# A change to a kernel

A Trainium2 kernel in raw Bass. Each change is traced through the code before it is run; then its result is given, and at the end why.

## The inputs

From the reference program:

~~~python
D_MODEL = 1024
BATCH = 1
SEQ = 256
DEPTH = 1
GRID_W = 64
CTX_LEN = 256
HEAD_DIM = 128
N_Q_HEADS = 8
N_KV_HEADS = 2
Q_PER_KV = N_Q_HEADS // N_KV_HEADS
Q_BLOCK = 128
ROPE_THETA = 10000.0
GLA_HEADS = 4
GLA_DK = D_MODEL // (2 * GLA_HEADS)
GLA_DV = D_MODEL // GLA_HEADS
GLA_GATE_RANK = 16
GLA_GATE_NORM = 16.0
GLA_CHUNK = 64
D_FF = 4 * D_MODEL
EPS = 1e-6
IN_SIZES = (
    N_KV_HEADS * HEAD_DIM,
    N_KV_HEADS * HEAD_DIM,
    GLA_HEADS * GLA_DK,
    GLA_HEADS * GLA_DV,
    GLA_GATE_RANK,
    GLA_GATE_RANK,
    N_Q_HEADS * HEAD_DIM,
    GLA_HEADS * GLA_DK,
    GLA_HEADS * GLA_DV,
    D_MODEL,
    D_MODEL,
)
N_CTX_GROUPS = 6
D_IN = int(sum(IN_SIZES))
IN_OFFSETS = tuple(int(o) for o in np.cumsum(IN_SIZES)[:-1])
CTX_COLS = int(sum(IN_SIZES[:N_CTX_GROUPS]))
N_MIXERS = 2
MLSTM_HEADS = 4
MLSTM_DK = 128
MLSTM_DV = D_MODEL // MLSTM_HEADS
MLSTM_CHUNK = 128
QK_WIDTH = MLSTM_HEADS * MLSTM_DK
V_WIDTH = MLSTM_HEADS * MLSTM_DV
PLE_DIM = 256
def setup_inputs(seed=0):
    out = dict(first_inputs(seed))
    for name, value in second_inputs(seed + 1).items():
        if name != "x":
            out[name + "_2"] = value
    return out
def setup_inputs(seed=0):
    import zlib
    import numpy as np
    out = dict(_drawn_inputs(seed))
    spreads = {}
    factors = {'norm1': 8.0,
     'q_norm': 39.29,
     'k_norm': 37.984,
     'b_gk_fwd': 8.0,
     'w_gk_bwd': 2.804,
     'b_gk_bwd': 8.0,
     'gla_norm': 22.524,
     'norm2': 17.589,
     'norm_ple_2': 200.0,
     'ple_gate_b_2': 200.0,
     'norm_mix_2': 44.96,
     'norm_mlp_2': 8.0,
     'mlstm_head_norm_2': 64.0,
     'p_2': 8.0,
     'mlstm_b_gates_2': 4.643,
     'ple_w_2': 8.0,
     'ple_gate_w_2': 8.0}
    for name, (base, spread) in spreads.items():
        noise = np.random.default_rng([zlib.crc32(name.encode()), seed]).standard_normal(out[name].shape)
        drawn = base * np.exp(spread * noise) if base else spread * noise
        out[name] = jnp.asarray(drawn.astype(out[name].dtype))
    for name, factor in factors.items():
        out[name] = (out[name] * factor).astype(out[name].dtype)
    return out
~~~

## The kernel

This version passes the check below. Parts that the changes do not touch are left out, as marked.

~~~python
from contextlib import ExitStack
import concourse.bass as bass
from concourse import mybir
import numpy as np
F32 = mybir.dt.float32
F32R = mybir.dt.float32r
U8 = mybir.dt.uint8
I32 = mybir.dt.int32
NO_SIGN = 0x7FFFFFFF
ALU = mybir.AluOpType
ACT = mybir.ActivationFunctionType
AX = mybir.AxisListType.X
P = 128
D = 1024
KC = D // P
T = 256
TT = T // P
NC = 512
RAW = 4
EPS = 1e-6
HD = 128
QH, KVH = 8, 2
GH = 4
# ... lines 24 to 28 left out
LEVELS = [128, 64, 32, 16, 8, 4, 2, 1]
# ... lines 30 to 49 left out
SPLIT_AT = {n: i for i, n in enumerate(SPLIT)}
SUNIT_AT = {n: sum(UNITS_OF[m] for m in SPLIT[:i]) for i, n in enumerate(SPLIT)}
# ... lines 52 to 65 left out
        return [("p", (t, j)) for j in range(2) for t in range(2)]
    return [("a", 0), ("a", 1)]
N_ATT = QH * TT
N_LVL = len(LEVELS)
# ... lines 70 to 75 stand in the diff
    _n[_k] += 1
    PUT_AT[_i] = (_k, _n[_k])
LATER = ("evac", "round", "cut", "att", "level", "gate", "log_decay", "decay", "gout", "gevac", "merge", "gstate", "mhead",
         "mgates")
# ... lines 80 to 83 left out
class Plan:
# ... lines 85 to 92 left out
    def woven(self, n, side=(), ada=None):
# ... lines 94 to 97 left out
        after = SPLIT[SPLIT_AT[n] + 1]
        done = 0
        for i, (g, q) in enumerate(parts):
# ... lines 101 to 119 left out
    def tile(self, n, between=(), last=False):
        groups = len(group_kinds(n))
        for g in range(groups):
# ... lines 123 to 133 left out
            for i, step in enumerate(steps):
# ... lines 135 to 139 left out
                    kind = late[0][0]
                    self.steps.append(late.pop(0))
                    if kind == "round" and late and late[0][0] == "cut":
                        self.steps.append(late.pop(0))
# ... lines 144 to 150 stand in the diff
        out.append(("level", s))
        if e == 2 and h + 1 < GH:
            out.append(("gate", h + 1))
        if e == 5 and h + 1 < GH:
            out.append(("log_decay", h + 1))
        if e == 0 and h > 0:
# ... lines 157 to 162 stand in the diff
    m = lambda h, i: ("merge", "gla", h, i)
    out = [("gout", 0), ("gevac", 0), m(0, 1), m(0, 2)]
    for h in range(1, GH):
        out += [("gout", h), ("gevac", h), m(h - 1, 3), m(h, 1), m(h - 1, 4), m(h, 2)]
# ... lines 167 to 169 left out
def mixer1_plan():
    strip = lambda *units: [("strip", u) for u in units]
    mm = lambda n, g, q, b: [("mm", n, g, 2 * q + b)]
    both = lambda n, g, q: mm(n, g, q, 0) + mm(n, g, q, 1)
# ... lines 174 to 196 left out
    p.woven("gv0", [[step, ("ada", 6, at[i])] if i in at else step for i, step in enumerate(lv[a:b])])
    at = {7: 2, 9: 3}
    p.woven("gv1", [[step, ("ada", 6, at[i])] if i in at else step for i, step in enumerate(lv[b:c])])
# ... lines 200 to 223 left out
    last = lambda j, t: ("last", "a", j, t)
# ... lines 225 to 265 left out
GROUP_AT = {k: i for i, k in enumerate(ORDER)}
# ... lines 267 to 278 left out
UNIT = {u: i for i, u in enumerate(CUTS)}
_first = [s[1:] for s in PLAN1 if s[0] == "round"][0:8]
HI_AT = {(n, j): _first.index((n, j)) if n in ("gk", "gq") else SUNIT_AT[n] + j for n in SPLIT for j in range(UNITS_OF[n])}
UNIT_AT = {n: UNIT[n, 0] for n, j in CUTS}
N_UNITS = len(CUTS)
TURNS = ["n0", "n1", "n2", "n3", "n4", "n5"]
TURN_AT = {n: i for i, n in enumerate(TURNS)}
# ... lines 286 to 288 left out
BLOCK_AT = {k: i for i, k in enumerate(BLOCKS)}
# ... lines 290 to 295 left out
STAT_AT = {n: i for i, n in enumerate(["n0", "n1", "k", "q"] + HEADS_OF["gla"] + ["n2", "n3", "mix0", "mix1"]
# ... lines 297 to 299 left out
SQ_AT = {n: i for i, n in enumerate(["n0", "n1", "n2", "n3", "n4", "n5"])}
# ... lines 301 to 314 left out
def build(nc, a, out):
    with ExitStack() as ctx:
        def sb(name, shape, dt=F32):
            return ctx.enter_context(nc.sbuf_tensor(name, shape, dt))
        def sem(name):
            return ctx.enter_context(nc.semaphore(name))
        raw = sb("raw", [P, RAW, 2, NC])
        w_hi = sb("w_hi", [P, 2, 8, NC], F32R)
        w_lo = sb("w_lo", [P, 2, 8, NC], F32R)
        act_hi = sb("act_hi", [P, KC, 2 * T], F32R)
        act_lo = sb("act_lo", [P, KC, 2 * T], F32R)
        small_hi = sb("small_hi", [P, 512], F32R)
        small_lo = sb("small_lo", [P, 768], F32R)
        pick = sb("pick", [P, 16])
        pick_r = sb("pick_r", [P, GH], F32R)
        small = sb("small", [P, 512])
        res = sb("res", [P, TT, D])
        arena = sb("arena", [P, 16, 1024])
        with nc.sbuf_tensor("gate_r", [P, 3 * NC], F32R) as gate_r:
            gate_w, gate_x = gate_r[0:GATE_K, 0:2 * NC], gate_r[0:GATE_K, 2 * NC:3 * NC]
        rows = sb("rows", [P, 2, D])
        cols = sb("cols", [P, N_COLS])
        mods = sb("mods", [P, 48, 2])
        gains = sb("gains", [P, 3, KC])
        rope = sb("rope", [P, TT, 2, HD])
        consts = sb("consts", [P, 6, P])
# ... lines 341 to 346 stand in the diff
        silu_c = sb("silu_c", [P, KC, 2])
        silu_e = sb("silu_e", [P, KC, 2])
        silu_m = small[:, 0:256].rearrange("p (k v) -> p k v", k=KC)
        psum = [ctx.enter_context(nc.psum_tensor(f"bank{i}", [P, NC], F32)) for i in range(8)]
        ident, u_strict, l_strict, u_incl, l_incl, ones = (consts[:, i, :] for i in range(6))
        tri_pair = consts[:, 3:5, :]
        def slots(first, n=1):
            return arena[:, first:first + n, :].rearrange("p s n -> p (s n)")
        def tiles2(first):
            return slots(first, 2).rearrange("p (t n) -> p t n", t=2)
# ... lines 357 to 362 left out
        gk_x = slots(5).rearrange("p (h t) -> p h t", h=GH)
        gq_x = slots(6).rearrange("p (h t) -> p h t", h=GH)
# ... lines 365 to 375 left out
        gx_b = [slots(12)[:, 0:512].rearrange("p (d t) -> p d t", d=2),
                slots(15)[:, 512:1024].rearrange("p (d t) -> p d t", d=2)]
        gx_l = slots(15)[:, 0:512].rearrange("p (d t) -> p d t", d=2)
# ... lines 379 to 385 stand in the diff
        tmp = slots(0).rearrange("p (b n) -> p b n", b=2)
        hid_r = slots(0).rearrange("p (b n) -> p b n", b=2)
        hid_h = slots(1).rearrange("p (b n) -> p b n", b=2)
# ... lines 389 to 417 left out
        q_scale = mg[:, 0:2, :]
        mg_l = mg[:, 2:4, :]
        mg_f = mg[:, 4:6, :]
# ... lines 421 to 428 stand in the diff
            step = T + w if m == 0 else w - T
            return bass.AP(d.tensor, d.offset + m * T, [d.ap[0], [2 * w, T // (2 * w)], [step, 2], [1, w]])
        def early_unit(p):
# ... lines 432 to 439 left out
        def qk_target(n):
            return k_t[:, n, :] if n < 2 else q_t[:, 2 * n - 4:2 * n - 2, :].rearrange("p h t -> p (h t)")
        def keys_queries(h):
# ... lines 443 to 450 stand in the diff
        ada_in = [sem(f"ada_in{p}") for p in range(EARLY_UNITS)]
        strips_done = sem("strips_done")
        unit_cut = sem("unit_cut")
        hi_done = sem("hi_done")
        masks_ready = sem("masks_ready")
# ... lines 456 to 485 left out
        lv_arg, lv_exp, lv_z, lv_mm, lv_put, lv_copied = (
            sem(n) for n in ("lv_arg", "lv_exp", "lv_z", "lv_mm", "lv_put", "lv_copied"))
        gout_done, gout_evac = sem("gout_done"), sem("gout_evac")
        gx_full = sem("gx_full")
# ... lines 490 to 508 left out
        block = ctx.enter_context(nc.Block())
        def wait_cut(eng, u):
            eng.wait_ge(unit_cut, u + 1)
# ... lines 512 to 517 stand in the diff
        def gain_shift(name):
            return {"n0": (gains[:, 0], mods[:, 0:KC, 0]), "n1": (gains[:, 1], mods[:, 0:KC, 1]),
                    "n2": (gains[:, 2], mods[:, 24:32, 0])}[name]
        def wait_landed(eng, round_, slot):
            eng.wait_ge(raw_in[slot], 16 * round_ + 16)
        def wait_used(eng, n):
            if n[1] == "u":
                eng.wait_ge(hid_done, UP0[n[0]] + 2 * int(n[2:]) + 2)
            elif n[1] == "d":
                eng.wait_ge(down_done, (FF_STEPS - 1) * "ab".index(n[0]) + int(n[2:]) + 1)
            else:
                last = len(group_kinds(n)) - 1
                eng.wait_ge(group_done, GROUP_AT[n, last] + 1)
        @block.sync
        def _(sp):
# ... lines 533 to 565 left out
            first = 2 * RAW
            rounds = (N_UNITS - first) // RAW
            with sp.Fori(0, rounds) as i:
                for s in range(RAW):
                    wait_cut(sp, RAW * i + (first - RAW + s))
                    sp.dma_start(raw[:, s], stream[RAW * i + (first + s)]).then_inc(raw_in[s], 16)
            for u in range(first + rounds * RAW, N_UNITS):
# ... lines 573 to 578 left out
        @block.gpsimd
        def _(pool):
            def cuts(tiles):
                for n in tiles:
                    if CUTS[UNIT_AT[n] - 1][0] not in POOL_CUTS:
                        wait_cut(pool, UNIT_AT[n] - 1)
                    for j in range(UNITS_OF[n]):
                        u, at = UNIT_AT[n] + j, slice(2 * j, 2 * j + 2)
# ... lines 587 to 594 left out
            for target, name in ((rope[:, :, :, :], "rope"), (mask_in, "lvl_mask")):
# ... lines 596 to 607 left out
            for name in ROOT_ON_POOL:
                pool.wait_ge(var_ready, STAT_AT[name] + 1)
                pool.tensor_tensor(stat[:, 6, 0:TT], stat[:, 5, 0:TT], root.broadcast_to([P, TT]),
# ... lines 611 to 622 left out
        @block.tensor
        def _(pe):
            def product(o, w, x, x_cols, n_cols, start, stop, feature_major=False, shared=False):
# ... lines 626 to 628 left out
                for m, (xs, ws) in enumerate(pairs):
# ... lines 630 to 633 left out
            def keep_awake(bank, n, columns=NC):
                moving = consts[:, 0:4, :].rearrange("p m n -> p (m n)")[:, 0:columns]
                for _ in range(n):
                    pe.matmul(bank[:, 0:columns], ident, moving, start=True, stop=True)
# ... lines 638 to 645 left out
            def mm(n, g, q):
# ... lines 647 to 684 left out
                elif kind == "p":
                    t, j = which
                    wait_cut(pe, UNIT[n, j])
                    for k in range(2):
                        w = (pw_w[0][j][:, 2 * k:2 * k + 2], pw_w[1][j][:, 2 * k:2 * k + 2])
                        x = [v[:, k, t * P:(t + 1) * P] for v in p_cut]
                        for m, (xs, ws) in enumerate(((x[1], w[0]), (x[0], w[0]), (x[0], w[1]))):
                            last = pe.matmul(o[:, :].rearrange("p (a n) -> p a n", a=2), xs, ws,
                                             start=(k == 0 and m == 0), stop=(k == 1 and m == 2))
                elif (n, g) == LAST_GROUP:
# ... lines 695 to 697 left out
                    for k in range(4 * (q % 2), 4 * (q % 2) + 4):
                        last = product(o[:, 0:hi - lo], chunk(n, k), acts(k),
                                       slice(base + which * P, base + which * P + P), slice(lo, hi), k == 0, k == KC - 1)
                    if q == 1:
                        last.then_inc(group_done, 1)
                elif kind == "a":
                    for k in (2 * q, 2 * q + 1):
# ... lines 705 to 708 left out
                        last = product(o[:, :], chunk(n, k), acts(k), slice(base + which * P, base + which * P + P),
                                       slice(0, NC), k == 0, k == KC - 1)
                elif n in ("gk", "gq", "mq"):
                    pairs = pieces(n, g) // 2
                    b = q % 2
                    for k in range(KC // pairs * (q // 2), KC // pairs * (q // 2 + 1)):
# ... lines 715 to 717 left out
                        last = product(o[:, b * T:(b + 1) * T], chunk(n, k), acts(k), slice(base, base + T),
                                       slice(c, c + P), k == 0 and b == 0, k == KC - 1, feature_major=True, shared=True)
                else:
                    b = q // 2
                    c = (2 * which + b) * P
                    for k in range(4 * (q % 2), 4 * (q % 2) + 4):
                        if g == 0 and b == 0 and k % 2 == 0:
                            wait_chunks(k)
                        last = product(o[:, b * T:(b + 1) * T], chunk(n, k), acts(k), slice(base, base + T),
                                       slice(c, c + P), k == 0, k == KC - 1, feature_major=True)
# ... lines 728 to 764 left out
            def qk_turn(part):
# ... lines 766 to 768 left out
                for n, bank in QK_BLOCKS[part]:
                    if n >= 4:
                        pe.wait_ge(qkt_act, n - 3)
                    for m in range(4):
# ... lines 773 to 777 left out
                        last = pe.transpose(psum[bank][:, m * P:(m + 1) * P], source, ident)
# ... lines 779 to 836 left out
            def gla_context_gate(h):
                if h == 0:
                    pe.wait_ge(lv_put, PUT_AT[N_ITEMS - 1][1])
# ... lines 840 to 847 left out
            def gla_gate(h):
# ... lines 849 to 851 left out
                    pe.wait_ge(gx_g, h)
                for d in range(2):
                    last = pe.matmul(psum[7][:, d * T:(d + 1) * T], gate_w[:, d * 512 + h * P:d * 512 + h * P + P],
# ... lines 855 to 880 stand in the diff
                            first = t * P + (64 * (1 - p // 2) if e == 2 else 32 * (p ^ 1) if e == 3 else 32 * p)
                            last = pe.matmul(o[32 * p:32 * p + 32, t * n_cols:(t + 1) * n_cols],
                                             keys[:, t * P + 32 * p:t * P + 32 * p + 32], queries[:, first:first + n_cols],
                                             start=True, stop=True, skip_group_check=True)
                last.then_inc(lv_mm, 1)
            def gla_out(h):
# ... lines 887 to 891 left out
                pe.wait_ge(gx_full, h + 1)
                for t in range(2):
                    o = psum[7][:, t * DV:(t + 1) * DV]
                    s = slice(t * P, (t + 1) * P)
                    for j in range(2):
                        pe.matmul(o, gx_s[h][:, SCORE_BLOCK[j, t], :], gv[:, j, h * DV:(h + 1) * DV],
# ... lines 898 to 900 left out
                    for d in range(2):
                        last = pe.matmul(o, keys_queries(h)[:, d, s], state_of(h)[:, d, :], start=False, stop=(d == 1))
                last.then_inc(gout_done, 1)
            def merge(name, h, part):
# ... lines 905 to 908 left out
                bank = psum[6 if name == "gla" else 6 + h % 2]
# ... lines 910 to 913 left out
                for t in range(TT):
                    for k in range(2):
                        last = pe.transpose(bank[:, (2 * t + k) * P:(2 * t + k + 1) * P],
                                            head_of(name, h)[:, t, k * P:(k + 1) * P], ident)
                last.then_inc(head_turned, 1)
            def first_up(tag, name):
# ... lines 920 to 925 left out
                for half in range(2):
                    pe.wait_ge(turn_done, 4 * i + 2 + 2 * half)
                    for g in range(2):
                        for b in range(2):
                            col = (2 * g + b) * P
                            for k in range(4 * half, 4 * half + 4):
                                if g == 0 and b == 0 and k % 2 == 0:
                                    wait_cut(pe, UNIT[tag + "u0", k // 2])
                                last = product(psum[4 + g][:, b * T:(b + 1) * T],
                                               (w_hi[:, ts, k], w_lo[:, ts, k]), acts(k), slice(0, T),
                                               slice(col, col + P), k == 0 and b == 0, k == KC - 1, feature_major=True,
# ... lines 937 to 941 left out
            def up(tag, i, c):
                first = UNIT_AT[tag + "u1"] - 8
                ts = SPLIT_AT[tag + "u1"] % 2
                for g in range(2):
                    if not (isinstance(i, int) and i < 2):
                        pe.wait_ge(relu_done, 2 * i + (UP0[tag] + g - 3))
                    for b in range(2):
                        col = (2 * g + b) * P
                        for k in range(KC):
                            if g == 0 and b == 0 and k % 2 == 0:
                                wait_cut(pe, 8 * i + (first + k // 2))
                            last = product(psum[4 + 2 * c + g][:, b * T:(b + 1) * T],
                                           (w_hi[:, ts, k], w_lo[:, ts, k]), acts(k), slice(0, T),
                                           slice(col, col + P), k == 0, k == KC - 1, feature_major=True)
                    last.then_inc(hid_done, 1)
            def down(tag, i, c, first=False):
                u0 = UNIT_AT[tag + "d0"]
                ts = SPLIT_AT[tag + "d0"] % 2
                if first and tag == "a":
                    pe.wait_ge(evac_act, EVAC["ada10", 0][1])
                pe.wait_ge(hlo_done, 2 * i + (UP0[tag] + 2))
                for j in range(2):
                    for u in range(2):
                        wait_cut(pe, 8 * i + (u0 + 2 * j + u))
                    for t in range(TT):
                        for k in range(4):
                            last = product(psum[2 * t + j][:, :], (w_hi[:, ts, 4 * j + k], w_lo[:, ts, 4 * j + k]),
                                           (act_hi[:, 4 * c + k], act_lo[:, 4 * c + k]),
                                           slice(T + t * P, T + t * P + P), slice(0, NC), first and k == 0, False)
                last.then_inc(down_done, 1)
            def last_down(tag, j, t):
# ... lines 973 to 978 left out
                for k in range(4):
                    last = product(psum[2 * t + j][:, :], (w_hi[:, ts, 4 * j + k], w_lo[:, ts, 4 * j + k]),
                                   (act_hi[:, 4 + k], act_lo[:, 4 + k]),
                                   slice(T + t * P, T + t * P + P), slice(0, NC), False, k == 3)
                last.then_inc(acc_done, 1)
            def mlp(tag, name):
                first_up(tag, name)
                up(tag, 1, 1)
                down(tag, 0, 0, first=True)
# ... lines 988 to 994 left out
            def m_gates(part):
# ... lines 996 to 1009 left out
                elif part == 1:
                    pe.wait_ge(mg_ls, 1)
                    for d, tri, summed in ((0, u_incl, 1), (1, l_incl, 0)):
                        o = psum[5][:, 4 * d:4 * d + 16].rearrange("p (t f) -> p t f", t=TT)[:, :, 0:4]
                        f = slice(8 * d + 4, 8 * d + 8)
# ... lines 1015 to 1032 left out
            def m_head(part, h):
                if part == "a":
# ... lines 1035 to 1045 left out
                    head = pick_r[0:32 + GH, h:h + 1].broadcast_to([32 + GH, P])
# ... lines 1047 to 1052 left out
                elif part == "c":
# ... lines 1054 to 1062 left out
                    for (d, t), parts in terms.items():
                        c0, o = (0, 0) if t == 0 else (P, DV + 1)
                        for n, (j, c) in enumerate(parts):
# ... lines 1066 to 1069 left out
                    for (d, t), parts in terms.items():
                        if t == 0:
                            continue
                        for n, (j, c) in enumerate(parts):
# ... lines 1074 to 1076 left out
            def strip(p):
                part, unit = p % 4, early_unit(p).rearrange("p (k n) -> p k n", k=4)
                half = slice(T * (part % 2), T * (part % 2) + T)
# ... lines 1080 to 1145 left out
        @block.scalar
        def _(act):
# ... lines 1148 to 1168 left out
            def evac(n, g):
                kind, which = group_kinds(n)[g]
                e, _ = EVAC[n, g]
                if n in ("pg0", "pg1"):
                    i = OUT_PIECES.index((which, int(n[2])))
                    for p, (lo, hi) in enumerate(OUT_HALVES[i]):
# ... lines 1175 to 1184 left out
                bank = psum[GROUP_AT[n, g] % 4]
                pair_view = bank[:, :].rearrange("p (b t) -> p b t", b=2)
                act.wait_ge(group_done, GROUP_AT[n, g] + 1)
                scale = 1.0
                i = bank[:, :]
# ... lines 1190 to 1194 left out
                elif n in ("gk", "gq", "mq", "mk"):
                    o = {"gk": gk_x, "gq": gq_x, "mq": mq_t, "mk": mk_t}[n][:, 2 * which:2 * which + 2, :]
                    i = pair_view
                    scale = QK_SCALE if n == "gq" else 1.0
                elif n in ("gv0", "gv1"):
                    if (n, g) == ("gv0", 0):
                        act.wait_ge(masks_ready, 1)
# ... lines 1202 to 1213 left out
                else:
# ... lines 1215 to 1218 left out
                    if n[:2] == "mv":
                        h = 2 * int(n[2])
                        o, i = mv[:, which, h:h + 2, 0:DV], bank[:, :].rearrange("p (h e) -> p h e", h=2)
# ... lines 1222 to 1224 left out
            def square_sum(name, source, tiles=range(TT)):
# ... lines 1226 to 1228 left out
                for n, (t, j) in enumerate(PIECES):
                    if t not in tiles:
                        continue
# ... lines 1232 to 1245 left out
            def guess(name, n, at=0):
                if name in ROOT_ON_POOL:
                    return
                s = slice(at, at + n)
# ... lines 1250 to 1333 left out
                log1p_exp(gx_l.rearrange("p d t -> p (d t)"), psum[7][:, :], gx_ln, h)
            def gla_keep(h):
                act.wait_ge(lv_arg, (h + 1) * N_LVL)
# ... lines 1337 to 1344 stand in the diff
                elif e == 2:
                    for a_, b_ in ((0, 64), (64, 0)):
                        rows_ = slice(a_, a_ + 64)
                        ins = act.activation(to[rows_, 0:2, b_:b_ + 64], blocks(rows_, 64), ACT.Copy)
                else:
                    for p in range(4):
                        rows_, c0 = slice(32 * p, 32 * p + 32), 32 * (p ^ 1)
# ... lines 1352 to 1368 stand in the diff
            def gla_expand(h):
                wait_put(act, (h + 1) * PER_HEAD - 1)
                for p in range(4):
                    rows_ = slice(32 * p, 32 * p + 32)
                    ins = act.activation(gx_s[h][rows_, 0:2, rows_], gx_c[rows_, h % 2], ACT.Copy)
                ins.then_inc(gx_full, 1)
# ... lines 1375 to 1483 left out
            for step in PLAN1 + [("mlp", "a")] + PLAN2 + [("mlp", "b")] + PLAN3:
# ... lines 1485 to 1544 left out
                elif kind == "rope":
                    if step[1] == "q" and step[2] % 2 == 0:
# ... lines 1547 to 1550 left out
                        for t in range(TT):
                            half = slice(j * NC, (j + 1) * NC)
# ... lines 1553 to 1555 left out
                elif kind == "qkturn":
                    if step[1] == 0:
                        act.wait_ge(gx_qin, GH)
                    for n, bank in QK_BLOCKS[step[1]]:
                        if n < 5:
                            act.wait_ge(qkt_done, n + 1)
                            act.activation(qk_target(n), psum[bank][:, :], ACT.Copy).then_inc(qkt_act, 1)
# ... lines 1563 to 1605 left out
        @block.vector
        def _(dve):
# ... lines 1608 to 1614 left out
            def split_unit(n, j):
                t, u = SPLIT_AT[n], UNIT[n, j]
                s = slice(2 * j, 2 * j + 2)
# ... lines 1618 to 1626 left out
            def ada(tile, j):
# ... lines 1628 to 1632 left out
                for k in range(2):
                    w, c = raw[:, u % RAW, k, :], silu_c[:, 2 * j + k, 0:1]
                    if j == 0 and k == 0:
                        chain(dve.tensor_scalar(ada_sum, w, c, None, ALU.mult))
                        continue
# ... lines 1638 to 1692 left out
            def norm_quarter(b):
                t, half = b % TT, slice(b // TT * NC, (b // TT + 1) * NC)
                dve.tensor_scalar(x_norm2[:, t, half], res[:, t, half], stat[:, 6, t:t + 1], None,
                                  ALU.mult).then_inc(norm_ready, 1)
            def turn(name, quarters=range(4)):
# ... lines 1698 to 1704 left out
                def lo(b):
                    dve.wait_ge(turn_hi, BLOCK_AT[name, b] + 1)
                    c = half + (b % TT) * P
                    s = slice(4 * (b // TT), 4 * (b // TT) + 4)
                    lo_part(act_lo[:, s, c:c + P], y[:, b], act_hi[:, s, c:c + P]).then_inc(turn_done, 1)
                for b in quarters:
                    if name in SHIFTED and b % 2 == 1:
                        continue
# ... lines 1713 to 1720 left out
                    else:
                        s = slice(4 * (b // TT), 4 * (b // TT) + 4)
                        src = psum[4 + b][:, :].rearrange("p (k t) -> p k t", k=4)
                        ins = dve.tensor_tensor(y[:, b], src, gain[:, s].unsqueeze(2).broadcast_to([P, 4, P]), ALU.mult)
# ... lines 1725 to 1737 left out
            def evac(n, g):
# ... lines 1739 to 1742 left out
                bank = psum[GROUP_AT[n, g] % 4]
                pair_view = bank[:, :].rearrange("p (b t) -> p b t", b=2)
                dve.wait_ge(group_done, GROUP_AT[n, g] + 1)
                if kind == "lr":
                    dve.wait_ge(lr_copied, 1)
                    dve.tensor_tensor(lr_sum, bank[0:2 * RANK, :], lr_b, ALU.add).then_inc(evac_dve, 1)
                elif kind == "fin":
                    c, s = 4 * int(n[3:]), stat[:, 7, 0:4]
                    chain(dve.tensor_reduce(s, bank[:, :].rearrange("p (b k) -> p b k", b=4), AX, ALU.add))
                    dve.tensor_tensor(mods[:, c:c + 4, 0], s, cols[:, C_ADA + c:C_ADA + c + 4],
                                      ALU.add).then_inc(evac_dve, 1)
                elif n[:3] == "wba":
                    dve.wait_ge(sig_ready, SIGMOIDS.index("ga" + n[3]) + 1)
                    gate = ga_half[int(n[3])][:, which, :]
                    dve.tensor_tensor(gate, bank[:, :], gate, ALU.mult).then_inc(evac_dve, 1)
                elif n[:3] == "wbg":
# ... lines 1759 to 1763 left out
                    dve.tensor_tensor(y, bank[:, :], y, ALU.mult).then_inc(evac_dve, 1)
                    dve.wait_ge(evac_dve, count)
                    dve.tensor_tensor(y, y, ga_half[j][:, which, :], ALU.add).then_inc(y_ready, 1)
                elif n[:2] == "wo":
                    half = slice(int(n[2]) * NC, (int(n[2]) + 1) * NC)
                    dve.tensor_tensor(tmp[:, which], bank[:, :], rows[:, 0, half], ALU.mult).then_inc(evac_dve, 1)
# ... lines 1770 to 1772 left out
                elif n[:3] == "wmo":
                    half = slice(int(n[3]) * NC, (int(n[3]) + 1) * NC)
                    dve.tensor_tensor(res[:, which, half], res[:, which, half], bank[:, :],
# ... lines 1776 to 1778 left out
                else:
                    j = int(n[2])
                    half, i = slice(j * NC, (j + 1) * NC), OUT_PIECES.index((which, j))
# ... lines 1782 to 1784 left out
                    for p, (lo, hi) in enumerate(OUT_HALVES[i]):
                        source = bank[:, lo:hi]
# ... lines 1787 to 1794 left out
            def gated(i, p=0):
                t, j = OUT_PIECES[i]
                lo, hi = OUT_HALVES[i][p]
                part, e_ = slice(j * NC + lo, j * NC + hi), pg_e[:, i % 2, lo:hi]
# ... lines 1799 to 1806 left out
            def rope_keys(part):
# ... lines 1808 to 1811 left out
                g = qk_row[:, 1, :].unsqueeze(1).broadcast_to([P, KVH, HD])
# ... lines 1813 to 1821 left out
                for t in ((0,), (1,), (2, 3))[part - 2]:
                    x = heads[t]
                    r = stat[:, 6, t * KVH:(t + 1) * KVH].unsqueeze(2).broadcast_to([P, KVH, HD])
                    chain(dve.tensor_tensor(x, x, r, ALU.mult))
                    ins = dve.tensor_tensor(x, x, g, ALU.mult)
                    if t >= TT:
                        continue
                    chain(ins)
                    cos = rope[:, t, 0, :].unsqueeze(1).broadcast_to([P, KVH, HD])
# ... lines 1831 to 1833 left out
                    for s in range(2):
                        w = sin[:, :, s, :].unsqueeze(1).broadcast_to([P, KVH, 2, HD // 4])
# ... lines 1836 to 1842 left out
            def rope_queries(part):
                j = part // 2
                half = slice(j * NC, (j + 1) * NC)
                split = lambda v: v.rearrange("p (h d) -> p h d", h=QH // 2)
                halves = lambda v: v.rearrange("p h (x s f) -> p h x s f", x=2, s=2)
                if part % 2 == 0:
                    if j == 0:
                        gain = qk_row[:, 0, :].rearrange("p (x s f) -> p x s f", x=2, s=2)
                        ins = dve.tensor_tensor(rope[:, :, 0, :], rope[:, :, 0, :],
                                                qk_row[:, 0, :].unsqueeze(1).broadcast_to([P, TT, HD]), ALU.mult)
# ... lines 1853 to 1865 left out
                for t in range(TT):
                    x = split(q_in[:, t, half])
                    a_, b_ = (split(slots(i)[:, half]) for i in (14, 15))
                    cos = rope[:, t, 0, :].unsqueeze(1).broadcast_to([P, QH // 2, HD])
                    sin = rope[:, t, 1, :].rearrange("p (x s f) -> p x s f", x=2, s=2)
                    dve.tensor_tensor(a_, x, cos, ALU.mult)
                    for s in range(2):
                        w = sin[:, :, s, :].unsqueeze(1).broadcast_to([P, QH // 2, 2, HD // 4])
# ... lines 1874 to 1901 left out
            def gla_state(j):
                h = j - 1
                if 0 <= h < GH:
                    dve.wait_ge(gs_exp, h + 1)
                    keys = gk_ctx[:, :, h * HD:(h + 1) * HD].unsqueeze(2).broadcast_to([P, 2, 2, HD])
                    dve.tensor_tensor(gs_b, gs_b, keys, ALU.mult).then_inc(gs_kd, 1)
# ... lines 1908 to 1922 left out
                dve.tensor_tensor_scan(b[:, 1, ::-1], gx_l[:, 1, ::-1], gx_l[:, 1, ::-1], 0.0, ALU.add,
                                       ALU.bypass).then_inc(gx_scan, 1)
            def gla_queries(h):
# ... lines 1926 to 1955 stand in the diff
                    k = n // PER_HEAD * N_LVL + e - 1
                    w = LEVELS[e - 1]
                    if e == 1:
                        dve.wait_ge(gx_scan, n // PER_HEAD + 1)
# ... lines 1960 to 1962 left out
                    b = gx_b[n // PER_HEAD % 2]
                    dve.tensor_tensor(o, b.rearrange("p d (n t) -> p d n t", t=2 * w), level_start(b, w),
                                      ALU.subtract).then_inc(lv_arg, 1)
                n = s
                if n < N_ITEMS and n % PER_HEAD > 0:
# ... lines 1968 to 1974 stand in the diff
                if part == 1:
                    dve.wait_ge(gout_evac, h + 1)
                    rstd_start(TT, DV)
                elif part == 2:
# ... lines 1979 to 1982 left out
                    gate, first = {"gla": (go_x, 0), "mix": (mo, 2 * h)}[name]
# ... lines 1984 to 1986 left out
                    for t in range(TT):
                        r = stat[:, 6, first + t:first + t + 1]
# ... lines 1989 to 1991 left out
                elif part == 4:
                    dve.wait_ge(head_turned, n + 1)
                    first = {"gla": C_GLA, "mix": C_HEAD}[name] + 2 * h
                    gain = cols[:, first:first + 2].unsqueeze(1).unsqueeze(3).broadcast_to([P, TT, 2, P])
                    bank = psum[6 if name == "gla" else 6 + h % 2]
                    dve.tensor_tensor(x.rearrange("p t (k i) -> p t k i", k=2),
                                      bank[:, :].rearrange("p (t k i) -> p t k i", t=TT, k=2), gain,
# ... lines 1999 to 2004 left out
            def cut_step(tag, up_, i):
                n = tag + ("u2" if up_ else "d1")
                for j in range(4):
                    s = slice(2 * j, 2 * j + 2)
# ... lines 2009 to 2011 left out
            def hidden(tag, i, c):
# ... lines 2013 to 2015 left out
                for g in range(2):
                    dve.wait_ge(hsq_done, 2 * i + (UP0[tag] + g + 1))
                    dve.wait_ge(hhi_done, 2 * i + (UP0[tag] + g + 1))
                    s = slice(4 * c + 2 * g, 4 * c + 2 * g + 2)
# ... lines 2020 to 2052 left out
            def last_down(tag, j, t):
                half = slice(j * NC, (j + 1) * NC)
# ... lines 2055 to 2115 left out
            def m_head(part, h):
# ... lines 2117 to 2129 left out
                elif part == "b":
                    dve.wait_ge(mh_exp, h + 1)
                    diag = m_d.rearrange("p j (b c) -> p j b c", c=P)[:, :, 0:3:2, :]
                    chain(dve.tensor_tensor(diag, diag, tri_pair.unsqueeze(1).broadcast_to([P, 2, 2, P]), ALU.mult))
# ... lines 2134 to 2140 left out
                elif part == "d":
# ... lines 2142 to 2154 left out
                    for t, lo, hi, bank, c in spans(0):
                        ins = dve.tensor_scalar(m_h[:, t, h * DV + lo:h * DV + hi], bank[:, c:c + hi - lo],
                                                stat[:, 0, 2 * t:2 * t + 1], None, ALU.mult)
                    chain(ins)
                    for t, lo, hi, bank, c in spans(1):
                        o = m_h[:, t, h * DV + lo:h * DV + hi]
                        ins = dve.scalar_tensor_tensor(out=o, in0=bank[:, c:c + hi - lo],
# ... lines 2162 to 2164 left out
            for step in PLAN1 + [("mlp", "a")] + PLAN2 + [("mlp", "b")] + PLAN3:
# ... lines 2166 to 2185 left out
                elif kind == "prepare":
# ... lines 2187 to 2194 left out
                    low = slice(4 * RANK, GATE_K)
# ... lines 2196 to 2198 left out
                    dve.tensor_reduce(diag_block[:, :], ident.rearrange("p (b i) -> p i b", b=4), AX, ALU.add)
                    dve.tensor_copy(lvl_mask[:, :, :], mask_in).then_inc(masks_ready, 1)
                elif kind == "mods":
                    q = step[1]
                    at = slice(2 * q, 2 * q + 2)
# ... lines 2204 to 2210 left out
                    dve.tensor_tensor(mods[:, 0:16, :].rearrange("p (a c) v -> p a c v", a=2)[:, :, at, :], sums,
                                      bias.unsqueeze(3).broadcast_to([P, 2, 2, 2]), ALU.add).then_inc(mods_ready, 1)
# ... lines 2213 to 2250 left out
                elif kind == "qkturn":
                    for n, bank in QK_BLOCKS[step[1]]:
                        if n == 5:
                            dve.wait_ge(qkt_done, n + 1)
                            dve.tensor_copy(qk_target(n), psum[bank][:, :]).then_inc(qkt_dve, 1)
                elif kind == "att":
                    attention(step[1])
                elif kind == "yturn":
                    j, t = step[1] // TT, step[1] % TT
                    dve.wait_ge(y_hi, step[1] + 1)
                    s = slice(4 * j, 4 * j + 4), slice(t * P, (t + 1) * P)
# ... lines 2262 to 2272 left out
                elif kind == "queries":
# ... lines 2274 to 2287 left out
def shape_constants():
# ... lines 2289 to 2291 left out
    masks = np.zeros((P, N_LVL - 3, 32), np.float32)
    for n, w in enumerate(LEVELS[3:]):
# ... lines 2294 to 2302 left out
    return {"consts": consts, "lvl_mask": masks, "rope": np.ascontiguousarray(rope),
# ... lines 2304 to 2325 left out
        elif n in single:
            parts[n] = tile(single[n][0], 0, single[n][1])
        elif stem in down:
# ... lines 2329 to 2355 left out
           "p_t": inp["p_2"][0, 0].T.reshape(2, P, T).transpose(1, 0, 2).reshape(P, 2 * T),
           "norm_final": inp["norm_final_2"], "ple_b": inp["ple_gate_b_2"][0]}
    return {n: np.ascontiguousarray(v) for n, v in out.items()}
def kernel(**inputs):
# ... lines 2360 to 2366 stand in the diff
    r = run_bass_kernel_spmd(nc, [{"in_" + n: v for n, v in data.items()}], core_ids=[0])
    return r.results[0]["out_0"]
~~~

## The check

Each version is built for the chip and then run in the instruction-level simulator with its race detector on. The run must end, and the outputs must be finite and agree with the reference within bounds. A version can fail by a data race, a semaphore race, a deadlock, NaN or inf, wrong values, a read of memory that it has not written, or a refusal by the build. The simulator fills memory that was never written with NaN and refuses most reads of bytes that still belong to an earlier tile.

## Change 1, to the kernel above

~~~diff
--- before.py
+++ after.py
@@ -70,6 +70,9 @@
 PER_HEAD = N_LVL + 1
 N_ITEMS = GH * PER_HEAD
 COPIED = (1, 2, 3)
+BATCHES = ((1, 0, 2, 3, 4), (5, 6, 7, 8))
+BATCH_OF = {e: i for i, b in enumerate(BATCHES) for e in b}
+LEVEL_AT = {1: (4, 0), 2: (4, 256), 3: (4, 384), 0: (5, 0), 4: (5, 64), 5: (6, 0), 6: (6, 64), 7: (6, 128), 8: (6, 192)}
 PUT_AT, _n = {}, {True: 0, False: 0}
 for _i in range(N_ITEMS):
     _k = _i % PER_HEAD in COPIED
@@ -144,7 +147,7 @@
             self.steps += late
 def level_steps():
     out = []
-    for s in range(N_ITEMS + 3):
+    for s in range(N_ITEMS + 6):
         h, e = s // PER_HEAD, s % PER_HEAD
         if e == 0 and h < GH:
             out.append(("decay", h))
@@ -157,6 +160,7 @@
             out.append(("keep", h - 1))
         if e == 2 and h > 0:
             out.append(("queries", h - 1))
+        if e == 5 and h > 0:
             out.append(("expand", h - 1))
     return out
 def out_steps():
@@ -341,6 +345,7 @@
         lvl_mask = sb("lvl_mask", [P, N_LVL - 3, 32], U8)
         diag_block = sb("diag_block", [P, 32])
         gx_c = sb("gx_c", [P, 2, 2, 32])
+        gx_more = sb("gx_more", [P, N_LVL - 3, 2 * T])
         stat = sb("stat", [P, 8, 16])
         mg = sb("mg", [P, 10, 16])
         gate_row = sb("gate_row", [P, 16])
@@ -379,7 +384,8 @@
         gx_s = [res[:, :, :].rearrange("p t n -> p (t n)")[:, h * 512:(h + 1) * 512].rearrange("p (b i) -> p b i", b=4)
                 for h in range(GH)]
         gx_z = [v.rearrange("p (m t) -> p m t", m=2) for v in (slots(13)[:, 512:1024], slots(9)[:, 0:512],
-                                                               slots(9)[:, 512:1024])]
+                                                               slots(9)[:, 512:1024],
+                                                               *(gx_more[:, i, :] for i in range(N_LVL - 3)))]
         gx_d = [slots(12)[:, 512:1024], slots(13)[:, 0:512]]
         gg_x = tiles2(14)
         mask_in = slots(0)[:, 0:(N_LVL - 3) * 32].rearrange("p (e i) -> p e i", e=N_LVL - 3)
@@ -421,8 +427,6 @@
         mg_b, mg_u, mg_e = (mg[:, i, :].rearrange("p (t d h) -> p t d h", t=2, d=2) for i in (6, 7, 9))
         SCORE_BLOCK = {(0, 0): 0, (1, 1): 1, (0, 1): 2, (1, 0): 3}
         turn_y = slots(12, 2).rearrange("p (b k t) -> p b k t", b=4, t=P)
-        def level_item(k):
-            return k // N_LVL * PER_HEAD + k % N_LVL + 1
         def level_start(b, w):
             return bass.AP(b.tensor, b.offset + w - 1, [b.ap[0], [T + 1, 2], [2 * w, T // (2 * w)], [0, 2 * w]])
         def crossed(d, m, w):
@@ -443,8 +447,9 @@
             return arena[:, 5:7, h * T:(h + 1) * T]
         def state_of(h):
             return gv[:, 2:4, h * DV:(h + 1) * DV]
-        def level_bank(n):
-            return psum[4 + n % 3][:, 0:T]
+        def level_out(n):
+            bank, first = LEVEL_AT[n % PER_HEAD]
+            return psum[bank][:, first:min(first + T, NC)]
         def head_of(name, h):
             return {"gla": gla_o, "mix": m_h}[name][:, :, h * DV:(h + 1) * DV]
         raw_in = [sem(f"raw_in{i}") for i in range(RAW)]
@@ -512,6 +517,8 @@
         def wait_block(eng, name, b):
             e, count = Y_AT[name, b]
             eng.wait_ge(turn_y_act if e else turn_y_dve, count)
+        def wait_level(eng, n):
+            eng.wait_ge(lv_mm, len(BATCHES) * (n // PER_HEAD) + BATCH_OF[n % PER_HEAD] + 1)
         def wait_put(eng, n):
             copied, count = PUT_AT[n]
             eng.wait_ge(lv_copied if copied else lv_put, count)
@@ -855,26 +862,29 @@
                                      gate_x[:, 0:T], start=True, stop=True)
                 last.then_inc(gx_mm, 1)
             def gla_level(s):
-                n = s - 1
-                if not 0 <= n < N_ITEMS:
-                    return
-                h, e = n // PER_HEAD, n % PER_HEAD
-                if n == 0:
+                h, e = s // PER_HEAD, s % PER_HEAD
+                if e == 5 and h < GH:
+                    level_batch(h, 0)
+                elif e == 0 and h > 0:
+                    level_batch(h - 1, 1)
+            def level_batch(h, batch):
+                if h == 0 and batch == 0:
                     pe.wait_ge(evac_act, EVAC["gq", 1][1])
-                if n >= 3:
-                    wait_put(pe, n - 3)
-                o = level_bank(n)
+                if h > 0:
+                    for e in BATCHES[batch]:
+                        wait_put(pe, (h - 1) * PER_HEAD + e)
+                pe.wait_ge(lv_z, h * N_LVL + max(BATCHES[batch]))
                 tile = [slice(0, P), slice(P, T)]
-                if e == 0:
-                    keys, queries = gk_x[:, h], gq_x[:, h]
-                else:
-                    k = h * N_LVL + e - 1
-                    pe.wait_ge(lv_z, k + 1)
-                    keys, queries = gx_z[k % 3][:, 0], gx_z[k % 3][:, 1]
-                if e == 1:
-                    for t in range(2):
-                        last = pe.matmul(o[:, tile[t]], keys[:, tile[t]], queries[:, tile[1 - t]], start=True, stop=True)
-                else:
+                for e in BATCHES[batch]:
+                    o = level_out(e)
+                    if e == 0:
+                        keys, queries = gk_x[:, h], gq_x[:, h]
+                    else:
+                        keys, queries = gx_z[e - 1][:, 0], gx_z[e - 1][:, 1]
+                    if e == 1:
+                        for t in range(2):
+                            last = pe.matmul(o[:, tile[t]], keys[:, tile[t]], queries[:, tile[1 - t]], start=True, stop=True)
+                        continue
                     n_cols = 64 if e == 2 else 32
                     for t in range(2):
                         for p in range(4):
@@ -1337,8 +1347,8 @@
                 act.activation(gx_b[h % 2], gx_b[h % 2], ACT.Exp, scale=1.0 / GATE_NORM).then_inc(gx_eq, 1)
             def gla_copy(n):
                 h, e = n // PER_HEAD, n % PER_HEAD
-                act.wait_ge(lv_mm, n + 1)
-                bank, to = level_bank(n), gx_s[h]
+                wait_level(act, n)
+                bank, to = level_out(n), gx_s[h]
                 blocks = lambda rows_, w: bank[rows_, 0:2 * w].rearrange("p (b i) -> p b i", b=2)
                 if e == 1:
                     ins = act.activation(to[:, 2:4, :], blocks(slice(0, P), P), ACT.Copy)
@@ -1352,17 +1362,17 @@
                         ins = act.activation(to[rows_, 0:2, c0:c0 + 32], blocks(rows_, 32), ACT.Copy)
                 ins.then_inc(lv_copied, 1)
             def gla_level(s):
-                n = s - 3
+                n = s - 5
                 if 0 <= n < N_ITEMS and PUT_AT[n][0]:
                     gla_copy(n)
                 n = s + 1
                 if n < N_ITEMS and n % PER_HEAD > 0:
                     k = n // PER_HEAD * N_LVL + n % PER_HEAD - 1
                     act.wait_ge(lv_arg, k + 1)
-                    if k >= 3:
-                        act.wait_ge(lv_mm, level_item(k - 3) + 1)
+                    if k >= N_LVL:
+                        wait_level(act, n - PER_HEAD)
                     for m in range(2):
-                        ins = act.activation(gx_z[k % 3][:, m].rearrange("p (n h t) -> p n h t", h=2, t=LEVELS[k % N_LVL]),
+                        ins = act.activation(gx_z[k % N_LVL][:, m].rearrange("p (n h t) -> p n h t", h=2, t=LEVELS[k % N_LVL]),
                                              crossed(gx_d[k % 2], m, LEVELS[k % N_LVL]), ACT.Exp,
                                              scale=(2 * m - 1) / GATE_NORM)
                     ins.then_inc(lv_exp, 1)
@@ -1926,30 +1936,31 @@
                 dve.wait_ge(gx_eq, h + 1)
                 dve.wait_ge(lv_z, (h + 1) * N_LVL)
                 kq = keys_queries(h)
-                dve.wait_ge(lv_mm, h * PER_HEAD + 1)
+                wait_level(dve, h * PER_HEAD)
                 chain(dve.tensor_tensor(kq[:, 0], gx_b[h % 2][:, 0], kq[:, 1], ALU.mult))
                 dve.tensor_tensor(kq[:, 1], gx_b[h % 2][:, 1], kq[:, 1], ALU.mult).then_inc(gx_qin, 1)
+            def gla_put(n):
+                h, e = n // PER_HEAD, n % PER_HEAD
+                wait_level(dve, n)
+                c = gx_c[:, h % 2]
+                block = level_out(n)[:, 0:64].rearrange("p (b i) -> p b i", b=2)
+                if n == 0:
+                    dve.wait_ge(masks_ready, 1)
+                if e == 0:
+                    if h >= 2:
+                        dve.wait_ge(gx_full, h - 1)
+                    ins = dve.scalar_tensor_tensor(out=c, in0=block, scalar=2.0,
+                                                   in1=diag_block[:, :].unsqueeze(1).broadcast_to([P, 2, 32]), op0=ALU.mult,
+                                                   op1=ALU.mult)
+                else:
+                    dve.wait_ge(lv_put, PUT_AT[n][1] - 1)
+                    mask = lvl_mask[:, e - 4, :].unsqueeze(1).broadcast_to([P, 2, 32])
+                    ins = dve.copy_predicated(c, mask, block)
+                ins.then_inc(lv_put, 1)
             def gla_level(s):
-                n = s - 3
-                if 0 <= n < N_ITEMS and not PUT_AT[n][0]:
-                    h, e = n // PER_HEAD, n % PER_HEAD
-                    dve.wait_ge(lv_mm, n + 1)
-                    bank, c = level_bank(n), gx_c[:, h % 2]
-                    blocks = lambda rows_, w: bank[rows_, 0:2 * w].rearrange("p (b i) -> p b i", b=2)
-                    whole = slice(0, P)
-                    if n == 0:
-                        dve.wait_ge(masks_ready, 1)
-                    if e == 0:
-                        if h >= 2:
-                            dve.wait_ge(gx_full, h - 1)
-                        ins = dve.scalar_tensor_tensor(out=c, in0=blocks(whole, 32), scalar=2.0,
-                                                       in1=diag_block[:, :].unsqueeze(1).broadcast_to([P, 2, 32]), op0=ALU.mult,
-                                                       op1=ALU.mult)
-                    else:
-                        dve.wait_ge(lv_put, PUT_AT[n][1] - 1)
-                        mask = lvl_mask[:, e - 4, :].unsqueeze(1).broadcast_to([P, 2, 32])
-                        ins = dve.copy_predicated(c, mask, blocks(whole, 32))
-                    ins.then_inc(lv_put, 1)
+                for n in (s - 6, s - 5):
+                    if 0 <= n < N_ITEMS and not PUT_AT[n][0] and (n % PER_HEAD == 0) == (n == s - 6):
+                        gla_put(n)
                 n = s + 1
                 if n < N_ITEMS and n % PER_HEAD > 0:
                     e = n % PER_HEAD
@@ -1968,7 +1979,7 @@
                     h, e = n // PER_HEAD, n % PER_HEAD
                     k = h * N_LVL + e - 1
                     dve.wait_ge(lv_exp, k + 1)
-                    dve.tensor_tensor(gx_z[k % 3], gx_z[k % 3], keys_queries(h), ALU.mult).then_inc(lv_z, 1)
+                    dve.tensor_tensor(gx_z[k % N_LVL], gx_z[k % N_LVL], keys_queries(h), ALU.mult).then_inc(lv_z, 1)
             def merge(name, h, part):
                 n = MERGED[name] + h
                 x = head_of(name, h)
@@ -2360,7 +2371,7 @@
     import concourse.bacc as bacc
     from concourse.bass_utils import run_bass_kernel_spmd
     data = laid_out({n: np.asarray(v) for n, v in inputs.items()}) | shape_constants()
-    nc = bacc.Bacc("TRN2", target_bir_lowering=False, num_devices=1)
+    nc = bacc.Bacc("TRN2", target_bir_lowering=False, num_devices=1, dynamic_dma_scratch_size=4096)
     a = {n: nc.dram_tensor("in_" + n, v.shape, F32, kind="ExternalInput").ap() for n, v in data.items()}
     out = nc.dram_tensor("out_0", (1, T, D), F32, kind="ExternalOutput").ap()
     build(nc, a, out)
~~~

### Trace

1. Hunks in order.
   - Constants: adds `BATCHES`, `BATCH_OF`, `LEVEL_AT` (banks 4, 5, 6).
   - `level_steps`: runs 42 steps instead of 39, and `expand` moves from e==2 to e==5.
   - SBUF: `gx_more` [128, 5, 512] F32, and `gx_z` grows from 3 to 8 buffers.
   - Helpers: `level_item` goes, `level_bank` becomes `level_out`, `wait_level` is added on `lv_mm`.
   - PE: one `level_batch` replaces one item per step, with one `lv_mm` increment per batch.
   - ACT: copies at `s - 5`, exp guard through `wait_level`.
   - DVE: the `gla_queries` wait, `gla_put`, and `gx_z[k % N_LVL]`.
   - Build: `dynamic_dma_scratch_size=4096`.

2. Space. `gx_more` takes 5*512*4 = 10240 bytes per partition. The Trainium skill's SBUF page gives 224 KiB active less 16 KiB of DMA scratch, 208 KiB usable. With a 4096-byte scratch the limit rises by 12288 bytes. The earlier total fitted in 208 KiB, so the new one is at most 218 KiB against 220 KiB. The margin is at least 2048 bytes whatever the unseen allocations are. A smaller ring must still hold the Pool DMAs. The visible ones (`rope`, `lvl_mask`) are a few tensors; the other Pool DMA lines are left out.

3. PE batch times. `e == 5` issues batch 0 of head h at s = 9h+5; `e == 0 and h > 0` issues batch 1 at s = 9h+9. Head 0 gives 5 and 9, head 1 gives 14 and 18, head 3 gives 32 and 36. The list reaches s = 41, so all eight batches run and `lv_mm` ends at 8. `wait_level` asks for 2h+1 or 2h+2, so every item has a reachable count. The increment sits on the batch's last matmul, and the TensorE page states that matmuls complete in program order, so it covers all items.

4. Are the operands ready? DVE multiplies item n at step n. Batch 0 waits `lv_z >= 8h + 4`, supplied at step 9h+4. Batch 1 waits 8h+8, supplied at 9h+8. PE reads `gx_z[e - 1]`, while ACT and DVE write `gx_z[k % N_LVL]` with k = 8h+e-1. The index is the same. Item 0 reads `gk_x` and `gq_x`; for head 0 the wait on `EVAC["gq", 1]` remains.

5. Can ACT overwrite a `gx_z` that PE still reads? For k >= 8 it runs `wait_level(act, n - PER_HEAD)`. Item 10 (h=1, e=1) waits `lv_mm >= 1`, PE step 5, while ACT is at step 9. Item 14 (e=5) waits `lv_mm >= 2`, PE step 9, while ACT is at step 13. Item 35 waits 6, PE step 27, at ACT step 34. DVE's multiply then waits `lv_exp`. This reuse is ordered without a cycle.

6. PSUM layout. Bank 4: e=1 uses 0..255, e=2 uses 256..383 (2*64), e=3 uses 384..447. Bank 5: e=0 uses 0..63, e=4 uses 64..127. Bank 6: four items of 64 columns, 0..255. `level_out` clips at 512, and e=3's 128-column view holds its 64 columns. No regions overlap. Each matmul has start and stop together, so clearing `has_written` bits in the shared bank harms no accumulation.

7. Bank collisions. ACT reads bank 4 only (`COPIED` = 1, 2, 3); DVE reads banks 5 and 6. While batch 1 writes bank 6, ACT and DVE may read banks 4 and 5, which is a different bank. Could batch 0 of the next head meet old readers? `wait_put(pe, (h - 1) * PER_HEAD + e)` covers all five items, copied ones through `lv_copied`, others through `lv_put`. Batch 1 covers 5 to 8 the same way. The signal at a batch's end also keeps readers of e=1 off bank 4 until PE has left it.

8. Consumer times. ACT copies e=1,2,3 at 9h+6, 9h+7, 9h+8, after batch 0. In DVE the test `(n % PER_HEAD == 0) == (n == s - 6)` selects e=0 at 9h+6 and e=4..8 at 9h+9..9h+13. At s=6 this is item 0; at s=9, item 4; at s=40, item 35. The order 0,4,5,6,7,8 matches the counts in `PUT_AT`, so `PUT_AT[n][1] - 1` is the previous put.

9. Expand. `expand` of head h follows level step 9h+14 and waits item 9h+8, put at step 9h+13. The last is at s=41, inside range(42). For `gx_c`, head 2's e=0 put at step 24 waits `gx_full >= 1`, set at step 14. Head 3's, at 33, waits 2, set at 23. The `gx_s` quarters written by the copies and by `expand` do not overlap, and `gla_out` waits `gx_full`, a later increment on the ACT queue.

10. Deadlock between lists. Every wait of PE's batches points to an earlier step: PE at 9h+5 needs DVE 9h+4 and puts up to 9h; PE at 9h+9 needs puts up to 9h+4. ACT exp needs DVE's argument of the same step, and DVE's puts ahead of that argument need earlier PE batches and, for e=0 of heads 2 and 3, ACT's `expand` of an earlier step. No cycle forms. The values of the cuts `a`, `b`, `c` in `lv[a:b]`, and the placing inside `woven`, are left out.

11. In-place queries. `gla_queries` overwrites `gk_x`/`gq_x` of its head. It waits `lv_z >= 8(h+1)` and `wait_level(dve, h * PER_HEAD)`, that is 2h+1, the batch holding e=0. Batch 1 reads only `gx_z`, so the overwrite at step 9h+11 is covered.

12. A wait lost with the old code: PE used to wait for item n-3, so head 3's copies of items 28 to 30 were ordered on PE itself. Now `level_batch(3, 1)` waits only for head 2's items. Can a later writer of bank 4 meet those ACT reads, at steps 33 to 35? `gla_context_gate` waits for item 35's `lv_put`, DVE step 40. Before that DVE ran `queries(3)` (step 38), which waits `gx_eq >= 4`, signalled by ACT's `keep(3)` at step 36, behind the copies on a queue that the PSUM page calls strict FIFO. The chain closes for this path. Waits in `qk_turn` are left out. The gla `merge` on bank 6 follows `gout` and DVE's own part 2 after the puts.

13. Operands and names. `gx_more[:, i, :]` rearranges to [P, 2, 256] like the older views and is defined above `gx_z`. It is F32 SBUF, legal for ACT, DVE and PE. Each new buffer is written by ACT's exp before the DVE multiply, so nothing unwritten is read. Printed code no longer uses `level_bank` or `level_item`.

14. Weighing. No printed line fails. The riskiest access is the reuse of bank 4 after head 3, closed by `dve.wait_ge(gx_eq, h + 1)` ahead of the last put. What remains is the plan's unseen slicing, the smaller DMA scratch and unseen users of banks 4 to 6. The forecast is that the version passes.

Verdict before the run: it passes the check (chance of passing: 80 in 100).

### Result

The version passed the check. It also gave the right result on a Trainium2 chip.

## Why change 1 passed

A near version failed with a data race:

~~~text
PsumBankConflict: PSUM bank conflict (core 0): DVE READ(bank4) and the earlier Activation READ(bank4) both use PSUM bank 4, partitions 0-31, and nothing orders them: the earlier instruction is Activation instruction #91 and engine DVE is only synchronized with Activation instructions through #87.
Prior Instruction I-4921 : ACT Activation wait:S[lv_mm]>=1 out=[dt.float32@res_set+256:[[2048, 128], [1, 256]]] in=[dt.float32@bank4_set:[[512, 128], [1, 256]], 0, 1, 0] func=ActivationFunctionType.Copy  update:S[lv_copied]++1
[cut]
~~~

From that version to this one:

~~~diff
--- before.py
+++ after.py
@@ -73,5 +73,5 @@
 BATCHES = ((1, 0, 2, 3, 4), (5, 6, 7, 8))
 BATCH_OF = {e: i for i, b in enumerate(BATCHES) for e in b}
-LEVEL_AT = {1: (4, 0), 2: (4, 256), 0: (4, 384), 3: (4, 448), 4: (5, 0), 5: (6, 0), 6: (6, 64), 7: (6, 128), 8: (6, 192)}
+LEVEL_AT = {1: (4, 0), 2: (4, 256), 3: (4, 384), 0: (5, 0), 4: (5, 64), 5: (6, 0), 6: (6, 64), 7: (6, 128), 8: (6, 192)}
 PUT_AT, _n = {}, {True: 0, False: 0}
 for _i in range(N_ITEMS):
~~~

The easiest place to break is PSUM bank sharing between the two readers of one batch. `last.then_inc(lv_mm, 1)` now fires once per batch, so items 0 to 4 of a head are all released at the same count. ACT copies items 1, 2 and 3, while DVE takes items 0 and 4, and no wait orders the reads of items 1 and 0 against each other. At step 6 ACT reads item 1 (`n = s - 5`) and DVE reads item 0 (`n == s - 6`), both behind `lv_mm` 1.

The line that keeps this right is `LEVEL_AT = {1: (4, 0), 2: (4, 256), 3: (4, 384), 0: (5, 0), 4: (5, 64), ...`: bank 4 holds only ACT's items, banks 5 and 6 only DVE's.

The near version had `0: (4, 384), 3: (4, 448)`. Its message shows ACT, waiting `S[lv_mm]>=1`, reading 256 columns of `bank4_set` into `res_set+256`. That is head 0's item 1 copy. The DVE instruction is cut off; it is likely item 0's `scalar_tensor_tensor`. The columns were disjoint, but the rule, in both the message and the Trainium skill's PSUM page, goes by bank and quadrant, two reads included. By that page the near version would also raise a collision on a chip if the reads overlapped (not run).

The trace in hindsight. The forecast was right. Step 7 decided it: "ACT reads bank 4 only", "DVE reads banks 5 and 6". Step 6 supplied the column map, and step 8 the read times, which recount correctly. Step 14 ranked the reuse of bank 4 after head 3 as riskiest; the near run shows that the split of banks between readers was the closer danger, and step 7 had already closed it. The result settles for this version the doubts resting on left-out lines: the smaller scratch in step 2, the `woven` slicing in step 10, and the `qk_turn` waits and the `merge` path in step 12.

To carry over. When several PSUM results are packed into shared banks and released by one semaphore count, list which engine reads each result, and check that no two engines without an ordering wait read the same bank and quadrant, even at disjoint columns.
